# A change to a kernel

A Trainium2 kernel in Tile for eight cores. Each change is traced through the code before it is run; then its result is given, and at the end why.

## The inputs

From the reference program:

~~~python
D_MODEL = 1024
BATCH = 1
SEQ = 512
DEPTH = 1
CHUNK = 64
N_META = 16
N_HEADS = 8
HEAD_DIM = 64
ATTN_WIDTH = N_HEADS * HEAD_DIM
Q_BLOCK = 128
POOL_WINDOWS = (2, 4, 8, 16)
POOL_GROUPS = len(POOL_WINDOWS)
POOL_WIDTH = D_MODEL // 2
POOL_GROUP_DIM = POOL_WIDTH // POOL_GROUPS
N_BRANCHES = 2
Q_OFF = 0
K_OFF = Q_OFF + ATTN_WIDTH
V_OFF = K_OFF + ATTN_WIDTH
F_OFF = V_OFF + ATTN_WIDTH
P_OFF = F_OFF + N_HEADS
G_OFF = P_OFF + POOL_WIDTH
IN_WIDTH = G_OFF + N_BRANCHES * D_MODEL
N_EXPERT_GROUPS = 4
EXPERTS_PER_GROUP = 8
EXPERT_HIDDEN = 256
TOP_K_EXPERTS = 2
RMS_EPS = 1e-6
kernel_name = "hybrid_fox_pool_hiermoe_block"
_drawn_inputs = setup_float32
def setup_float32(seed: int = 0) -> dict:
    key = jax.random.key(0)
    ks = jax.random.split(key, 20)
    f32 = jnp.float32
    D, G, E, F = D_MODEL, N_EXPERT_GROUPS, EXPERTS_PER_GROUP, EXPERT_HIDDEN
    nrm = lambda k, shape, fan_in: jax.random.normal(k, shape, f32) * (fan_in ** -0.5)
    return {
        "x": jax.random.normal(ks[0], (BATCH, SEQ, D), f32),
        "meta_tokens": jax.random.normal(ks[1], (N_META, D), f32),
        "norm_mix_g": 1.0 + 0.05 * jax.random.normal(ks[2], (DEPTH, D), f32),
        "w_in": nrm(ks[3], (DEPTH, D, IN_WIDTH), D),
        "b_forget": jax.random.uniform(ks[4], (DEPTH, N_HEADS), f32, 3.0, 6.0),
        "q_norm_g": 1.0 + 0.05 * jax.random.normal(ks[5], (DEPTH, HEAD_DIM), f32),
        "k_norm_g": 1.0 + 0.05 * jax.random.normal(ks[6], (DEPTH, HEAD_DIM), f32),
        "w_up_attn": nrm(ks[7], (DEPTH, ATTN_WIDTH, D), ATTN_WIDTH),
        "w_pool": nrm(ks[8], (DEPTH, POOL_GROUPS, POOL_GROUP_DIM, POOL_GROUP_DIM), POOL_GROUP_DIM),
        "pool_scale": 1.0 + 0.1 * jax.random.normal(ks[9], (DEPTH, POOL_WIDTH), f32),
        "w_up_pool": nrm(ks[10], (DEPTH, POOL_WIDTH, D), POOL_WIDTH),
        "w_out": nrm(ks[11], (DEPTH, D, D), D),
        "norm_ffn_g": 1.0 + 0.05 * jax.random.normal(ks[12], (DEPTH, D), f32),
        "w_group": nrm(ks[13], (DEPTH, D, G), D),
        "b_group": 0.01 * jax.random.normal(ks[14], (DEPTH, G), f32),
        "w_router": nrm(ks[15], (DEPTH, D, G * E), D),
        "b_router": 0.01 * jax.random.normal(ks[16], (DEPTH, G * E), f32),
        "w1": nrm(ks[17], (DEPTH, G, E, D, F), D),
        "w3": nrm(ks[18], (DEPTH, G, E, D, F), D),
        "w2": nrm(ks[19], (DEPTH, G, E, F, D), F),
    }
def setup_float32(seed=0):
    import zlib
    import numpy as np
    out = dict(_drawn_inputs(seed))
    spreads = {}
    factors = {'q_norm_g': 3.275, 'k_norm_g': 3.395, 'b_group': 3.49, 'b_router': 4.338}
    for name, (base, spread) in spreads.items():
        noise = np.random.default_rng([zlib.crc32(name.encode()), seed]).standard_normal(out[name].shape)
        drawn = base * np.exp(spread * noise) if base else spread * noise
        out[name] = __import__('jax').numpy.asarray(drawn.astype(out[name].dtype))
    for name, factor in factors.items():
        out[name] = (out[name] * factor).astype(out[name].dtype)
    return out
def setup_inputs():
    return {k: jnp.asarray(v).astype(jnp.bfloat16) for k, v in setup_float32(0).items()}
~~~

## The kernel

This version passes the check below.

~~~python
import numpy as np
import ml_dtypes
from concourse import mybir
import concourse.bass as bass
from concourse.libnrt import PhysicalAddress, get_dma_mask_from_physical, logical_to_physical_core_id
BF = mybir.dt.bfloat16
F32 = mybir.dt.float32
I32 = mybir.dt.int32
ALU = mybir.AluOpType
ACT = mybir.ActivationFunctionType
AX = mybir.AxisListType
CHIP = [list(range(8))]
CAP = 64
EPS = 1e-6
def input_shard_spec():
    ex = (None, ("core_a", "core_b"), "hbm", None, None)
    return {"w1": ex, "w3": ex, "w2": ex}
def _const_table():
    p = np.arange(128)[:, None]
    f = np.arange(128)[None, :]
    ident = (p == f).astype(np.float32)
    mask = np.where(f > p, -1e30, 0.0)
    tri_inc = (p <= f).astype(np.float32)
    halfsum = (p % 64 == f % 64).astype(np.float32)
    tri_str = ((p < f % 64) & (p < 64)).astype(np.float32)
    iota = np.broadcast_to(np.arange(64)[None, :], (128, 64)).astype(np.float32)
    own = np.zeros((128, 2, 4), np.float32)
    for q in range(128):
        for pr in range(2):
            own[q, pr, 2 * pr + q // 64] = 1.0
    own = own.reshape(128, 8)
    return np.concatenate([ident, mask, tri_inc, halfsum, tri_str, iota, own], axis=1).astype(ml_dtypes.bfloat16)
def _band_table():
    out = np.zeros((8, 128, 3, 128), np.float32)
    p = np.arange(128)[:, None]
    f = np.arange(128)[None, :]
    for c in range(8):
        w = 2 ** (c // 2 + 1)
        d = f - p
        out[c, :, 0] = ((d >= 0) & (d < w)) / w - (d == 0)
        out[c, :, 1] = (d + 128 < w) / w
        dm = 16 + f - p
        out[c, :, 2] = ((dm < w) & (p < 16)) / w
    return out.reshape(8 * 128, 384).astype(ml_dtypes.bfloat16)
def _rank0(arm):
    node = arm.node_id_4
    me = arm.logical
    base = me - me % 8
    return me % 8, base, node
def collect(nc, tc, cc, sem, src, slots, whole):
    for arm in tc.SwitchCoreId([mybir.EngineType.Pool], n=512):
        rank, base, node = _rank0(arm)
        zero = logical_to_physical_core_id(base, node)
        if rank:
            pa = PhysicalAddress.from_phys(zero, node_id=node)
            cc.remote_dma(slots[rank], src, remote_sem=sem, pid=pa.pnc, routing_id=pa.rid,
                          dma_engine_mask=get_dma_mask_from_physical(arm.pa.phys, zero))
        else:
            total = sum(bin(get_dma_mask_from_physical(logical_to_physical_core_id(base + r, node), zero)).count("1") for r in range(1, 8))
            cc.wait_inc(sem, total, acquire=[whole])
def kernel(tc, ins, outs):
    nc = tc.nc
    out = outs[0]
    V, A, G, PE, SP = nc.vector, nc.scalar, nc.gpsimd, nc.tensor, nc.sync
    ctab_d = nc.inline_tensor(_const_table(), name="ctab")
    band_d = nc.inline_tensor(_band_table(), name="bandtab")
    with (
        tc.sbuf_pool(name="per", bufs=1) as per,
        tc.sbuf_pool(name="wk", bufs=2) as wk,
        tc.psum_pool(name="ps1", bufs=6) as ps1,
        tc.psum_pool(name="ps2", bufs=1) as ps2,
        tc.manual_schedule(),
    ):
        def T(shape, dt, name):
            return per.tile(shape, dt, name=name)
        def bank(shape, dt, name):
            return ps1.tile(shape, dt, name=name, tag="b1")
        def bank2(shape, dt, name):
            return ps2.tile(shape, dt, name=name, tag="b2")
        A.preload_act_table_set("natural_log_exp_and_others")
        R = range
        ctab = T([128, 712], BF, "ctab")
        xm = T([16, 1024], BF, "xm")
        xt = T([128, 4, 1024], BF, "xt")
        pv = T([128, 12], BF, "pv")
        gq = T([128, 2, 64], BF, "gq")
        A.dma_start(out=ctab[:, 0:128], in_=ctab_d[:, 0:128])
        A.dma_start(out=xm[:], in_=ins["meta_tokens"][:, :])
        for j in R(4):
            SP.dma_start(out=xt[:, j, :], in_=ins["x"][0, 128 * j:128 * j + 128, :])
        pid = SP.partition_id()
        with nc.allow_non_contiguous_dma(reason="gain vectors"):
            G.dma_start(out=pv[:, 0:8], in_=ins["norm_mix_g"][0, :].rearrange("(a p) -> p a", p=128))
            G.dma_start(out=gq[:, 0, :], in_=ins["q_norm_g"][0:1, :].partition_broadcast(128))
            G.dma_start(out=gq[:, 1, :], in_=ins["k_norm_g"][0:1, :].partition_broadcast(128))
        ident = ctab[:, 0:128]
        maskn = ctab[:, 128:256]
        iota = ctab[:, 640:704]
        own = ctab[:, 704:712].rearrange("p (a b) -> p a b", a=2)
        wq = T([128, 8, 257], BF, "wq")
        wg = T([128, 8, 2, 128], BF, "wg")
        bfg = T([128, 1], BF, "bfg")
        band = T([128, 3, 128], BF, "band")
        xo = T([128, 512], BF, "xo")
        w_in = ins["w_in"][0].rearrange("(a p) n -> p a n", p=128)
        with nc.allow_non_contiguous_dma(reason="column slices"):
            for n, o in enumerate((0, 512, 1024, 1544)):
                SP.dma_start(out=wq[:, :, 64 * n:64 * n + 64], in_=w_in[:, :, bass.ds(o + pid * 64, 64)])
            SP.dma_start(out=wq[:, :, 256:257], in_=w_in[:, :, bass.ds(1536 + pid, 1)])
            SP.dma_start(out=bfg[:], in_=ins["b_forget"][0:1, bass.ds(pid, 1)].partition_broadcast(128))
            SP.dma_start(out=ctab[:, 128:712], in_=ctab_d[:, 128:712])
            for n, o in enumerate((2056, 3080)):
                SP.dma_start(out=wg[:, :, n, :], in_=w_in[:, :, bass.ds(o + pid * 128, 128)])
            SP.dma_start(out=band[:].rearrange("p a b -> p (a b)"), in_=band_d[bass.ds(pid * 128, 128), :])
            for h in R(2):
                SP.dma_start(out=xo[64 * h:64 * h + 64, :], in_=ins["x"][0, bass.ds(pid * 64, 64), 512 * h:512 * h + 512])
        WA = T([128, 4, 1024], BF, "WA")
        WU = T([128, 4, 1024], BF, "WU")
        WP = T([128, 4, 4, 128], BF, "WP")
        WO = T([128, 8, 1024], BF, "WO")
        w13 = T([128, 4, 8, 512], BF, "w13")
        w2 = T([128, 4, 2, 1024], BF, "w2")
        wgr = T([128, 8, 36], BF, "wgr")
        g2 = T([128, 512], BF, "g2")
        brt = T([128, 36], BF, "brt")
        G.memset(WP[:], 0.0)
        wpf = ins["w_pool"][0].rearrange("g c d -> (g c) d")
        SP.dma_start(out=WU[:], in_=ins["w_up_pool"][0].rearrange("(a p) d -> p a d", p=128))
        for c in R(8):
            SP.dma_start(out=WP[16 * c:16 * c + 16, :, c // 2, :], in_=wpf[64 * c:64 * c + 64, :].rearrange("(j i) d -> i j d", i=16))
        with nc.allow_non_contiguous_dma(reason="small router weights"):
            SP.dma_start(out=pv[:, 8:12], in_=ins["pool_scale"][0, :].rearrange("(a p) -> p a", p=128))
        for c in R(8):
            SP.dma_start(out=WA[16 * c:16 * c + 16], in_=ins["w_up_attn"][0, 64 * c:64 * c + 64, :].rearrange("(j i) d -> i j d", i=16))
        def loadO(a):
            SP.dma_start(out=WO[:, 2 * a:2 * a + 2], in_=ins["w_out"][0, 256 * a:256 * a + 256].rearrange("(a p) d -> p a d", p=128))
        def load1(e):
            SP.dma_start(out=w13[:, e, :, 0:256], in_=ins["w1"][0, 0, e].rearrange("(a p) f -> p a f", p=128))
        def load3(e):
            SP.dma_start(out=w13[:, e, :, 256:512], in_=ins["w3"][0, 0, e].rearrange("(a p) f -> p a f", p=128))
        def load2(e):
            SP.dma_start(out=w2[:, e], in_=ins["w2"][0, 0, e].rearrange("(a p) d -> p a d", p=128))
        def hold(*aps):
            for ap in aps:
                G.memset(ap, 0.0)
        loadO(0)
        loadO(1)
        warm = T([128, 512], BF, "warm")
        V.memset(warm[:], 0.0)
        def spin(n):
            wps_ = bank([128, 512], F32, "spin")
            for k in R(n):
                PE.matmul(wps_[:], lhsT=warm[:, 0:128], rhs=warm[:], start=True, stop=True)
        spin(8)
        onesf = T([128, 128], F32, "onesf")
        V.memset(onesf[:], 1.0)
        onesb = T([128, 128], BF, "onesb")
        V.memset(onesb[:], 1.0)
        ss = T([128, 5], F32, "ss")
        V.memset(ss[:], 1024.0)
        sp = T([128, 9], F32, "sp")
        V.memset(sp[:], 0.0)
        s2 = T([128, 5, 2], F32, "s2")
        V.memset(s2[:], 64.0)
        zf = T([128, 5], F32, "zf")
        V.memset(zf[:], 0.0)
        qB = T([66, 512], BF, "qB")
        V.memset(qB[64:66, :], 1.0)
        mkz = T([128, 15, 4], BF, "mkz")
        V.memset(mkz[:], 0.0)
        mhalf = T([128, 1], F32, "mhalf")
        V.memset(mhalf[:], -0.5)
        gm1 = T([128, 8], F32, "gm1")
        G.tensor_scalar(gm1[:], pv[:, 0:8], -1.0, None, op0=ALU.add)
        Gb = T([128, 64], F32, "Gb")
        G.tensor_tensor(Gb[:], gq[:, 0, :], gq[:, 1, :], op=ALU.mult)
        G.tensor_scalar(Gb[:], Gb[:], 0.125, None, op0=ALU.mult)
        wS = T([128, 8, 257], BF, "wS")
        for n in R(2):
            G.tensor_tensor(wS[:, :, 64 * n:64 * n + 64], wq[:, :, 64 * n:64 * n + 64], gm1[:].unsqueeze(2).to_broadcast((128, 8, 64)), op=ALU.mult)
        trif = T([128, 128], F32, "trif")
        G.tensor_copy(trif[:], ctab[:, 256:384])
        bff = T([128, 1], F32, "bff")
        G.tensor_copy(bff[:], bfg[:])
        xT = T([128, 8, 528], BF, "xT")
        junk = T([128, 1024], BF, "junk")
        def xpose(j):
            n = 16 if j == 0 else 128
            src = xm if j == 0 else xt[:, j - 1, :]
            tp = bank([128, 8, n], BF, f"tp{j}")
            for dk in R(8):
                PE.transpose(tp[:, dk, :], src[0:n, 128 * dk:128 * dk + 128], ident[0:n, 0:n])
            c0 = 0 if j == 0 else 16 + 128 * (j - 1)
            V.tensor_copy(xT[:, :, c0:c0 + n], tp[:])
            A.activation(junk[0:n, :], src[0:n, :], ACT.Square, accum_out=ss[0:n, j:j + 1])
        for j in R(5):
            xpose(j)
        for n in R(2, 4):
            V.tensor_tensor(wS[:, :, 64 * n:64 * n + 64], wq[:, :, 64 * n:64 * n + 64], pv[:, 0:8].unsqueeze(2).to_broadcast((128, 8, 64)), op=ALU.mult)
        V.tensor_tensor(wS[:, :, 256], wq[:, :, 256], pv[:, 0:8], op=ALU.mult)
        ms = T([128, 5], F32, "ms")
        V.tensor_scalar(ms[:], ss[:], 1.0 / 1024, EPS, op0=ALU.mult, op1=ALU.add)
        epsv = T([128, 5], F32, "epsv")
        V.tensor_scalar(epsv[:], ms[:], EPS, None, op0=ALU.mult)
        lnm = T([128, 5], F32, "lnm")
        A.activation(lnm[:], ms[:], ACT.Ln)
        r1 = T([128, 5], F32, "r1")
        A.activation(r1[:], lnm[:], ACT.Exp, scale=-0.5)
        rhl = T([128, 4, 2], BF, "rhl")
        V.tensor_copy(rhl[:, :, 0], r1[:, 1:5])
        V.tensor_tensor(rhl[:, :, 1], r1[:, 1:5], rhl[:, :, 0], op=ALU.subtract)
        for n in R(2):
            G.tensor_tensor(wg[:, :, n, :], wg[:, :, n, :], pv[:, 0:8].unsqueeze(2).to_broadcast((128, 8, 128)), op=ALU.mult)
        qx = T([128, 5, 128], BF, "qx")
        kx = T([128, 5, 128], BF, "kx")
        kf = T([128, 5, 66], BF, "kf")
        vu = T([128, 5, 128], BF, "vu")
        s3t = ps2.tile([128, 1024], F32, name="s3t")
        PP = {}
        def cols(j):
            return (16, 0) if j == 0 else (128, 16 + 128 * (j - 1))
        def projA(j):
            n, c0 = cols(j)
            pp = s3t if j == 4 else bank([128, 512], F32, f"proj{j}")
            PP[j] = pp
            for dk in R(8):
                PE.matmul(pp[0:n, 0:128], lhsT=xT[:, dk, c0:c0 + n], rhs=wq[:, dk, 0:128], start=dk == 0, stop=False)
        def projB(j):
            n, c0 = cols(j)
            pp = PP[j]
            for dk in R(8):
                PE.matmul(pp[0:n, 0:128], lhsT=xT[:, dk, c0:c0 + n], rhs=wS[:, dk, 0:128], start=False, stop=dk == 7)
            for dk in R(8):
                PE.matmul(pp[0:n, 128:257], lhsT=xT[:, dk, c0:c0 + n], rhs=wS[:, dk, 128:257], start=dk == 0, stop=dk == 7)
        tq = T([128, 4, 64], F32, "tq")
        def stage1(j):
            n, c0 = cols(j)
            pp = PP[j]
            sq = wk.tile([128, 2, 64], F32, name="sq")
            A.activation(sq[0:n], pp[0:n, 0:128].rearrange("p (a b) -> p a b", a=2), ACT.Square)
            V.tensor_scalar(zf[0:n, j:j + 1], pp[0:n, 256:257], r1[0:n, j:j + 1], bff[0:n, :], op0=ALU.mult, op1=ALU.add)
            if j:
                V.tensor_tensor(tq[:, j - 1, :], pp[:, 0:64], Gb[:], op=ALU.mult)
            V.tensor_reduce(s2[0:n, j, :], sq[0:n], axis=AX.X, op=ALU.add)
        def vucp(j):
            n, c0 = cols(j)
            A.activation(vu[0:n, j, :], PP[j][0:n, 128:256], ACT.Copy, scale=r1[0:n, j:j + 1])
        s3 = T([128, 5, 2], F32, "s3")
        rq = T([128, 5, 2], F32, "rq")
        ez = T([128, 5], F32, "ez")
        nz = T([128, 5], F32, "nz")
        def batch(a, b):
            V.scalar_tensor_tensor(s3[:, a:b], s2[:, a:b], 1.0 / 64, epsv[:, a:b].unsqueeze(2).to_broadcast((128, b - a, 2)), op0=ALU.mult, op1=ALU.add)
            V.scalar_tensor_tensor(ez[:, a:b], zf[:, a:b], -1.0, zf[:, a:b], op0=ALU.mult, op1=ALU.min)
            V.tensor_scalar(nz[:, a:b], zf[:, a:b], -1.0, 0.0, op0=ALU.mult, op1=ALU.max)
            A.activation(s3[:, a:b], s3[:, a:b], ACT.Ln)
            A.activation(ez[:, a:b], ez[:, a:b], ACT.Exp)
            A.activation(rq[:, a:b], s3[:, a:b], ACT.Exp, scale=-0.5)
            A.activation(ez[:, a:b], ez[:, a:b], ACT.Ln, bias=1.0)
            if a == 0:
                V.tensor_tensor(sp[0:16, 4:5], nz[0:16, 0:1], ez[0:16, 0:1], op=ALU.add)
            a_ = max(a, 1)
            V.tensor_tensor(sp[:, 4 + a_:4 + b], nz[:, a_:b], ez[:, a_:b], op=ALU.add)
        def stage2(j):
            n, c0 = cols(j)
            pp = PP[j]
            A.activation(kx[0:n, j, :].rearrange("p (a b) -> p a b", a=2), pp[0:n, 64:128].unsqueeze(1).to_broadcast((n, 2, 64)), ACT.Copy, scale=rq[0:n, j, 1:2])
            if j:
                A.activation(qx[:, j, 0:64], tq[:, j - 1, :], ACT.Copy, scale=rq[:, j, 0:1])
                qf = wk.tile([128, 64], F32, name="qf")
                G.tensor_scalar(qf[:], tq[:, j - 1, :], rq[:, j, 0:1], None, op0=ALU.mult)
                G.tensor_tensor(qx[:, j, 64:128], qf[:], qx[:, j, 0:64], op=ALU.subtract)
            V.scalar_tensor_tensor(kf[0:n, j, 0:64], pp[0:n, 64:128], rq[0:n, j, 1:2], kx[0:n, j, 0:64], op0=ALU.mult, op1=ALU.subtract)
        QA = T([128, 512], BF, "QA")
        kA = T([128, 528], BF, "kA")
        kB = T([66, 528], BF, "kB")
        CP = {}
        pre = T([128, 2], F32, "pre")
        def cum(a, b):
            cps = bank([128, 8], F32, f"cps{a}")
            CP[a] = cps
            PE.matmul(cps[:, a:b], lhsT=trif[:], rhs=sp[:, 4 + a:4 + b], start=True, stop=False)
            if a == 0:
                for k in R(1, b):
                    PE.matmul(cps[:, a:b], lhsT=onesf[:], rhs=sp[:, 4 + a - k:4 + b - k], start=False, stop=k == b - 1)
                V.tensor_reduce(pre[:, 0:1], sp[:, 4:7], axis=AX.X, op=ALU.add)
            else:
                V.tensor_tensor(pre[:, 1:2], pre[:, 0:1], sp[:, 7:8], op=ALU.add)
                PE.matmul(cps[:, a:b], lhsT=onesf[:], rhs=pre[:], start=False, stop=True)
        def cumcp(a, b):
            cps = CP[a]
            V.tensor_copy(kf[:, a:b, 64], cps[:, a:b])
            V.tensor_tensor(kf[:, a:b, 65], cps[:, a:b], kf[:, a:b, 64], op=ALU.subtract)
        TR = {}
        def tr_mm(a, b):
            q0, q1 = cols(max(a, 1))[1] - 16, cols(b)[1] - 16
            k0, k1 = cols(a)[1], cols(b)[1]
            t1 = bank([128, 272], BF, f"tka{a}")
            t2 = bank([128, 2, 272], BF, f"tqb{a}")
            for j in R(a, b):
                n, c0 = cols(j)
                PE.transpose(t1[:, c0 - k0:c0 - k0 + n], kx[0:n, j, :], ident[0:n, 0:n])
                if j:
                    PE.transpose(t2[:, 0, c0 - 16 - q0:c0 - 16 - q0 + n], qx[:, j, :], ident)
                PE.transpose(t2[0:66, 1, c0 - k0:c0 - k0 + n], kf[0:n, j, :], ident[0:n, 0:n])
            TR[a] = (q0, q1, k0, k1, t1, t2)
        def tr_ev(a, b):
            q0, q1, k0, k1, t1, t2 = TR[a]
            if a == 0:
                A.copy(kA[:, k0:k1], t1[:, 0:k1 - k0])
            V.tensor_copy(QA[:, q0:q1], t2[:, 0, 0:q1 - q0])
            V.tensor_copy(kB[:, k0:k1], t2[0:66, 1, 0:k1 - k0])
            V.tensor_copy(qB[0:64, q0:q1], QA[0:64, q0:q1])
        sA = T([64, 8, 64], BF, "sA")
        sAf = sA[:].rearrange("p s t -> p (s t)")
        ST = {}
        def scores(i):
            nk = 16 + 128 * (i + 1)
            sps = s3t if i == 3 else bank([128, 512], F32, f"s{i}")
            qs = slice(128 * i, 128 * i + 128)
            for a, b in ((0, min(nk, 512)), (512, nk)):
                if a < b:
                    PE.matmul(sps[:, a:b], lhsT=QA[:, qs], rhs=kA[:, a:b], start=True, stop=False)
                    PE.matmul(sps[:, a:b], lhsT=qB[:, qs], rhs=kB[:, a:b], start=False, stop=True)
            if nk > 512:
                PE.matmul(sps[:, 400:512], lhsT=ident, rhs=maskn[:, 0:112], start=False, stop=True, skip_group_check=True)
                PE.matmul(sps[:, 512:nk], lhsT=ident, rhs=maskn[:, 112:128], start=False, stop=True, skip_group_check=True)
            else:
                PE.matmul(sps[:, nk - 128:nk], lhsT=ident, rhs=maskn, start=False, stop=True, skip_group_check=True)
            mneg = wk.tile([128, 1], F32, name="mneg", bufs=4)
            V.tensor_reduce(mneg[:], sps[:, 0:nk], axis=AX.X, op=ALU.max, negate=True)
            P = wk.tile([128, 528], BF, name="P", bufs=4)
            sm = wk.tile([128, 1], F32, name="sm", bufs=4)
            A.activation(P[:, 0:nk], sps[:, 0:nk], ACT.Exp, bias=mneg[:], accum_out=sm[:])
            ST[i] = (P, sm)
        DG, PTP = {}, {}
        def norm(i):
            rs = wk.tile([128, 1], F32, name="rs")
            V.reciprocal(rs[:], ST[i][1][:])
            DG[i] = wk.tile([128, 128], BF, name="dg", bufs=4)
            V.tensor_scalar(DG[i][:], ident, rs[:], None, op0=ALU.mult)
        def pmm(i):
            P, dg = ST[i][0], DG[i]
            k = (i + 1) // 2
            ptA = bank([128, 3, 128], F32, f"ptA{i}")
            ptB = bank([128, 2, 128], F32, f"ptB{i}")
            PTP[i] = (ptA, ptB)
            PE.matmul(ptA[0:16, 2, :], lhsT=P[:, 0:16], rhs=dg[:], start=True, stop=True)
            for b in R(i + 1):
                PE.matmul(ptA[:, b, :] if b < k else ptB[:, b - k, :], lhsT=P[:, 16 + 128 * b:144 + 128 * b], rhs=dg[:], start=True, stop=True)
        def pev(i):
            k = (i + 1) // 2
            ptA, ptB = PTP[i]
            PT = wk.tile([128, 5, 128], BF, name="PT", bufs=4)
            A.copy(PT[0:16, 4, :], ptA[0:16, 2, :])
            if k:
                A.copy(PT[:, 0:k, :], ptA[:, 0:k, :])
            V.tensor_copy(PT[:, k:i + 1, :], ptB[:, 0:i + 1 - k, :])
            ST[i] = PT
        OP = {}
        def outs_mm(i):
            PT = ST[i]
            ops = bank([64, 128], F32, f"o{i}")
            PE.matmul(ops[:], lhsT=vu[0:16, 0, 0:64], rhs=PT[0:16, 4, :], start=True, stop=False)
            for b in R(i + 1):
                PE.matmul(ops[:], lhsT=vu[:, b + 1, 0:64], rhs=PT[:, b, :], start=False, stop=b == i)
            OP[i] = ops
        def outs_ev(i):
            V.tensor_scalar(sAf[:, 128 * i:128 * i + 128], OP[i][:], 0.5, None, op0=ALU.mult)
        gate = T([128, 8, 2, 64], BF, "gate")
        rbc = T([128, 512], F32, "rbc")
        GP = {}
        rrow = T([2, 512], BF, "rrow")
        RB = []
        def rbcast():
            rp = bank([2, 512], BF, "rp")
            for j in R(4):
                PE.transpose(rp[:, 128 * j:128 * j + 128], rhl[:, j, :], ident)
            V.tensor_copy(rrow[:], rp[:])
        def rbcast2():
            rps = bank([128, 512], F32, "rps")
            PE.matmul(rps[:], lhsT=onesb[0:2, :], rhs=rrow[:], start=True, stop=True)
            RB.append(rps)
        def rbcast3():
            V.tensor_copy(rbc[:], RB[0][:])
        def gmm(b, d0, d1):
            if d0 == 0:
                GP[b] = bank([128, 512], F32, f"gp{b}")
            for dk in R(d0, d1):
                PE.matmul(GP[b][:], lhsT=wg[:, dk, b, :], rhs=xT[:, dk, 16:528], start=dk == 0, stop=dk == 7)
        def gev(b):
            zg = wk.tile([128, 512], F32, name="zg", bufs=1)
            V.tensor_tensor(zg[:], GP[b][:], rbc[:], op=ALU.mult)
            A.activation(gate[:, :, b, :], zg[:].rearrange("p (s t) -> p s t", s=8), ACT.Tanh, scale=0.5)
        sB = T([64, 8, 64], BF, "sB")
        def pooling():
            mx = bank([64, 512], F32, "mx")
            for j in R(1, 5):
                dst = mx[:, 128 * j - 128:128 * j]
                PE.matmul(dst, lhsT=vu[:, j, 64:128], rhs=band[:, 0, :], start=True, stop=False)
                if j == 1:
                    PE.matmul(dst, lhsT=vu[0:16, 0, 64:128], rhs=band[0:16, 2, :], start=False, stop=True)
                else:
                    PE.matmul(dst, lhsT=vu[:, j - 1, 64:128], rhs=band[:, 1, :], start=False, stop=True)
            A.copy(sB[:].rearrange("p s t -> p (s t)"), mx[:])
        gR = T([128, 8, 2, 64], BF, "gR")
        aR = T([128, 4, 64], BF, "aR")
        bR = T([128, 4, 64], BF, "bR")
        for j in R(5):
            projA(j)
        projB(0)
        rbcast()
        projB(1)
        stage1(0)
        vucp(0)
        projB(2)
        stage1(1)
        vucp(1)
        projB(3)
        stage1(2)
        vucp(2)
        batch(0, 3)
        projB(4)
        cum(0, 3)
        rbcast2()
        stage1(3)
        stage2(0)
        stage2(1)
        stage1(4)
        stage2(2)
        cumcp(0, 3)
        gmm(0, 0, 4)
        tr_mm(0, 3)
        batch(3, 5)
        cum(3, 5)
        gmm(0, 4, 8)
        tr_ev(0, 3)
        stage2(3)
        stage2(4)
        cumcp(3, 5)
        vucp(3)
        vucp(4)
        scores(0)
        tr_mm(3, 5)
        A.copy(kA[:, TR[3][2]:TR[3][3]], TR[3][4][:, 0:256])
        scores(1)
        pooling()
        cc1 = tc.collective(replica_groups=CHIP, shared_outs=[gR[:], bR[:], aR[:]], sems=3)
        cc = cc1.__enter__()
        inc_b = cc.remote_dma_broadcast_einops(bR[:], sB[:], remote_sem=cc.sems[1],
                                               rearrange="R (j p) S t -> S (R p) j t", sizes={"p": 16})
        hold(WO[0:1, 4:8:2, 0:1])
        for h in R(2):
            SP.dma_start(out=g2[64 * h:64 * h + 64, :], in_=ins["norm_ffn_g"][0:1, 512 * h:512 * h + 512].partition_broadcast(64))
        with nc.allow_non_contiguous_dma(reason="small router weights"):
            SP.dma_start(out=wgr[:, :, 0:4], in_=ins["w_group"][0].rearrange("(a p) e -> p a e", p=128))
            SP.dma_start(out=wgr[:, :, 4:36], in_=ins["w_router"][0].rearrange("(a p) e -> p a e", p=128))
            SP.dma_start(out=brt[:, 0:4], in_=ins["b_group"][0:1, :].partition_broadcast(128))
            SP.dma_start(out=brt[:, 4:36], in_=ins["b_router"][0:1, :].partition_broadcast(128))
        loadO(2)
        loadO(3)
        load1(0)
        tr_ev(3, 5)
        norm(0)
        norm(1)
        scores(2)
        scores(3)
        pmm(0)
        pmm(1)
        pev(0)
        pev(1)
        gmm(1, 0, 4)
        norm(2)
        pmm(2)
        outs_mm(0)
        outs_mm(1)
        norm(3)
        pmm(3)
        A.preload_act_table_set("exp_and_others")
        rbcast3()
        outs_ev(0)
        outs_ev(1)
        pev(2)
        pev(3)
        gev(0)
        cc.wait_inc(cc.sems[1], inc_b, acquire=[bR[:]])
        wps = bank([128, 4, 64], F32, "wps")
        for g in R(4):
            for j in R(4):
                PE.matmul(wps[:, g, :], lhsT=WP[:, j, g, :], rhs=bR[:, j, :], start=j == 0, stop=j == 3)
        yp = T([128, 4, 64], BF, "yp")
        V.scalar_tensor_tensor(yp[:], wps[:], 0.5, pv[:, 8:12].unsqueeze(2).to_broadcast((128, 4, 64)), op0=ALU.mult, op1=ALU.mult)
        gmm(1, 4, 8)
        gev(1)
        outs_mm(2)
        outs_mm(3)
        outs_ev(2)
        outs_ev(3)
        inc_g = cc.remote_dma_broadcast_einops(gR[:].rearrange("p r b t -> p r (b t)"), gate[:].rearrange("p s b t -> p s (b t)"),
                                               remote_sem=cc.sems[0], rearrange="R p S f -> S p R f")
        inc_a = cc.remote_dma_broadcast_einops(aR[:], sA[:], remote_sem=cc.sems[2],
                                               rearrange="R (j p) S t -> S (R p) j t", sizes={"p": 16})
        hold(w13[0:1, 0, 0, 256:257], w13[0:1, 1, 0, 0:512:256])
        load3(0)
        load1(1)
        load3(1)
        yp_ps = bank([128, 8, 64], F32, "yp_ps")
        for m in R(8):
            for j in R(4):
                PE.matmul(yp_ps[:, m, :], lhsT=WU[:, j, 128 * m:128 * m + 128], rhs=yp[:, j, :], start=j == 0, stop=j == 3)
        halff = T([128, 128], F32, "halff")
        G.tensor_copy(halff[:], ctab[:, 384:512])
        cc.wait_inc(cc.sems[2], inc_a, acquire=[aR[:]])
        cc.wait_inc(cc.sems[0], inc_g, acquire=[gR[:]])
        cc1.__exit__(None, None, None)
        gb = T([128, 8, 64], F32, "gb")
        V.scalar_tensor_tensor(gb[:], gR[:, :, 1, :], 1.0, yp_ps[:], op0=ALU.add, op1=ALU.mult)
        hps = [bank([128, 256], F32, f"hps{c}") for c in R(2)]
        for c in R(2):
            for h in R(2):
                PE.matmul(hps[c][64 * h:64 * h + 64, :], lhsT=ident[:, 64 * h:64 * h + 64], rhs=xo[:, 256 * c:256 * c + 256], start=True, stop=False)
        ga = rbc[:].rearrange("p (m t) -> p m t", m=8)
        mg = T([128, 8, 64], BF, "mg")
        for q in R(2):
            ya_ps = bank([128, 4, 64], F32, f"ya{q}")
            for m in R(4):
                for j in R(4):
                    PE.matmul(ya_ps[:, m, :], lhsT=WA[:, j, 128 * (4 * q + m):128 * (4 * q + m) + 128], rhs=aR[:, j, :], start=j == 0, stop=j == 3)
            qs = slice(4 * q, 4 * q + 4)
            V.scalar_tensor_tensor(ga[:, qs, :], gR[:, qs, 0, :], 1.0, ya_ps[:], op0=ALU.add, op1=ALU.mult)
            V.tensor_tensor(mg[:, qs, :], ga[:, qs, :], gb[:, qs, :], op=ALU.add)
        for c in R(2):
            for dk in R(8):
                for h in R(2):
                    o = 512 * h + 256 * c
                    PE.matmul(hps[c][64 * h:64 * h + 64, :], lhsT=mg[:, dk, :], rhs=WO[:, dk, o:o + 256],
                              start=False, stop=dk == 7)
        hg = T([128, 512], BF, "hg")
        ss2 = T([128, 2], F32, "ss2")
        V.tensor_tensor(hg[:, 0:256], hps[0][:], g2[:, 0:256], op=ALU.mult)
        for c in R(2):
            A.activation(junk[:, 0:256], hps[c][:], ACT.Square, accum_out=ss2[:, c:c + 1])
        V.tensor_tensor(hg[:, 256:512], hps[1][:], g2[:, 256:512], op=ALU.mult)
        hnR = T([128, 2, 8, 256], BF, "hnR")
        mR = mkz[:, 7:15, :]
        cR = T([128, 8, 5], F32, "cR")
        cc2 = tc.collective(replica_groups=CHIP, shared_outs=[hnR[:], mkz[:], cR[:]], sems=4)
        cc = cc2.__enter__()
        inc_h = cc.remote_dma_broadcast_einops(hnR[:, 0], hg[:, 0:256], remote_sem=cc.sems[0], repeat="R p f -> S p R f")
        inc_h2 = cc.remote_dma_broadcast_einops(hnR[:, 1], hg[:, 256:512], remote_sem=cc.sems[3], repeat="R p f -> S p R f")
        hold(w13[0:1, 2, 0, 0:1])
        load1(2)
        sps2 = bank([128, 1], F32, "sps2")
        htp = [bank([128, 2, 128], BF, f"htp{c}") for c in R(2)]
        for c in R(4):
            PE.transpose(htp[c // 2][:, c % 2, :], hg[:, 128 * c:128 * c + 128], ident)
        for c in R(2):
            PE.matmul(sps2[:], lhsT=halff[:], rhs=ss2[:, c:c + 1], start=c == 0, stop=c == 1)
        hT = T([128, 4, 128], BF, "hT")
        A.copy(hT[:, 0:2, :], htp[0][:])
        ms2 = T([128, 1], F32, "ms2")
        V.tensor_scalar(ms2[:], sps2[:], 1.0 / 1024, EPS, op0=ALU.mult, op1=ALU.add)
        V.tensor_copy(hT[:, 2:4, :], htp[1][:])
        r2 = T([128, 1], F32, "r2")
        G.tensor_tensor(r2[:], ms2[:], mhalf[:], op=ALU.pow)
        lgp = bank([128, 36], F32, "lgp")
        for h in R(2):
            for c in R(4):
                for u in R(2):
                    PE.matmul(lgp[64 * u:64 * u + 64, :], lhsT=hT[:, c, 64 * h:64 * h + 64], rhs=wgr[:, 4 * h + c, :],
                              start=h + c == 0, stop=h + c == 4)
        lg = T([128, 36], F32, "lg")
        V.scalar_tensor_tensor(lg[:], lgp[:], r2[:], brt[:], op0=ALU.mult, op1=ALU.add)
        gmx = T([128, 1], F32, "gmx")
        V.tensor_reduce(gmx[:], lg[:, 0:4], axis=AX.X, op=ALU.max)
        pen = T([128, 4], F32, "pen")
        V.tensor_scalar(pen[:], lg[:, 0:4], gmx[:], -1e30, op0=ALU.is_lt, op1=ALU.mult)
        em = T([128, 4, 8], F32, "em")
        V.tensor_tensor(em[:], lg[:, 4:36].rearrange("p (g e) -> p g e", g=4), pen[:].unsqueeze(2).to_broadcast((128, 4, 8)), op=ALU.add)
        emf = em[:].rearrange("p g e -> p (g e)")
        t8 = T([128, 8], F32, "t8")
        V.max(t8[:], emf)
        mks = T([128, 8, 4], BF, "mks")
        mksf = mks[:].rearrange("p s e -> p (s e)")
        V.tensor_scalar(mksf, emf, t8[:, 1:2], None, op0=ALU.is_ge)
        inc_m = cc.remote_dma_broadcast_einops(mR, mks[:], remote_sem=cc.sems[1], rearrange="R p S e -> S p R e")
        hold(w13[0:1, 2, 0, 256:257], w13[0:1, 3, 0, 0:512:256])
        load3(2)
        load1(3)
        load3(3)
        gmn = T([128, 1], F32, "gmn")
        V.tensor_scalar(gmn[:], gmx[:], -1.0, None, op0=ALU.mult)
        nm1 = T([128, 1], F32, "nm1")
        V.tensor_scalar(nm1[:], t8[:, 0:1], -1.0, None, op0=ALU.mult)
        ge = T([128, 4], F32, "ge")
        gs = T([128, 1], F32, "gs")
        A.activation(ge[:], lg[:, 0:4], ACT.Exp, bias=gmn[:], accum_out=gs[:])
        ee = T([128, 32], F32, "ee")
        A.activation(ee[:], emf, ACT.Exp, bias=nm1[:])
        A.preload_act_table_set("silu_and_others")
        h2 = T([128, 512], F32, "h2")
        for c in R(2):
            A.copy(h2[:, 256 * c:256 * c + 256], hps[c][:])
        spin(6)
        cc.wait_inc(cc.sems[1], inc_m, acquire=[mR])
        tristr = ctab[:, 512:640]
        pps = bank([128, 8, 4], F32, "pps")
        PE.matmul(pps[:], lhsT=tristr[0:64, :], rhs=mkz[0:64, 7:15, :], start=True, stop=False)
        for k in R(1, 8):
            PE.matmul(pps[:], lhsT=onesb[0:64, :], rhs=mkz[0:64, 7 - k:15 - k, :], start=False, stop=k == 7)
        ninv = T([128, 8, 4], F32, "ninv")
        V.tensor_scalar(ninv[:], mR, -4096.0, 4096.0, op0=ALU.mult, op1=ALU.add)
        pos = T([128, 8, 4], F32, "pos")
        posb0 = T([128, 8, 4], BF, "posb0")
        V.tensor_tensor(posb0[:], pps[:], ninv[:], op=ALU.add)
        V.tensor_tensor(pos[:], pps[:], ninv[:], op=ALU.add)
        spin(4)
        cc.wait_inc(cc.sems[0], inc_h, acquire=[hnR[:, 0]])
        cc.wait_inc(cc.sems[3], inc_h2, acquire=[hnR[:, 1]])
        flag = T([64, 1], I32, "flag")
        tot = T([64, 4], F32, "tot")
        nover = {}
        def overflow():
            V.tensor_tensor(tot[32:64], pos[32:64, 7, :], ninv[32:64, 7, :], op=ALU.subtract)
            V.tensor_tensor(tot[32:64], tot[32:64], mR[32:64, 7, :], op=ALU.add)
            V.tensor_reduce(flag[32:64], tot[32:64], axis=AX.X, op=ALU.max)
        ys = xt[:].rearrange("p a b -> p (a b)").rearrange("p (q s f) -> p q s f", q=2, s=8)
        cwb_ = T([128, 8, 5], BF, "cwb")
        def weights():
            cw = T([128, 32], F32, "cw")
            cs = T([128, 1], F32, "cs")
            V.scalar_tensor_tensor(cw[:], ee[:], 1.0, mksf, op0=ALU.mult, op1=ALU.mult, accum_out=cs[:])
            den = T([128, 1], F32, "den")
            V.tensor_tensor(den[:], gs[:], cs[:], op=ALU.mult)
            rden = T([128, 1], F32, "rden")
            V.reciprocal(rden[:], den[:])
            cmb = T([128, 8, 5], F32, "cmb")
            V.tensor_scalar(cmb[:, :, 0:4], cw[:].rearrange("p (s e) -> p s e", e=4), rden[:], None, op0=ALU.mult)
            V.tensor_copy(cmb[:, :, 4:5], r2[:].unsqueeze(1).to_broadcast((128, 8, 1)))
            inc_c = cc.remote_dma_broadcast_einops(cR[:], cmb[:], remote_sem=cc.sems[2], rearrange="R p S e -> S p R e")
            hold(w2[0:1, :, 0, 0:1])
            for e in R(4):
                load2(e)
            cc.wait_inc(cc.sems[2], inc_c, acquire=[cR[:]])
            cc2.__exit__(None, None, None)
            return cwb_
        def moe_pass(k):
            sel = wk.tile([128, 8, 256], BF, name="sel", bufs=1)
            for r in R(8):
                if r == 6:
                    for e in R(4):
                        G.tensor_scalar(sel[:, r, 64 * e:64 * e + 64], iota, pos[:, r, e:e + 1], None, op0=ALU.is_equal)
                else:
                    V.tensor_tensor(sel[:, r, :].rearrange("p (e s) -> p e s", e=4), iota.unsqueeze(1).to_broadcast((128, 4, 64)),
                                    posb0[:, r, :].unsqueeze(2).to_broadcast((128, 4, 64)), op=ALU.is_equal)
            if k == 0:
                overflow()
            cwb = weights() if k == 0 else cwb_
            gx = wk.tile([128, 8, 256], BF, name="gx", bufs=1)
            ga_ = [[bank([128, 256], F32, f"ga{c}{h}") for h in R(2)] for c in R(2)]
            for r in R(8):
                for c in R(2):
                    for h in R(2):
                        PE.matmul(ga_[c][h][:], lhsT=hnR[64 * h:64 * h + 64, 0, r, 128 * c:128 * c + 128],
                                  rhs=sel[64 * h:64 * h + 64, r, :], start=r == 0, stop=r == 7)
            for c in R(2):
                V.tensor_copy(gx[:, c, :], ga_[c][0][:])
                A.copy(gx[:, 4 + c, :], ga_[c][1][:])
            if k == 0:
                V.tensor_copy(cwb[:], cR[:])
            gp_ = [bank([128, 2, 256], F32, f"gp{h}") for h in R(2)]
            for c in R(2):
                for r in R(8):
                    for h in R(2):
                        PE.matmul(gp_[h][:, c, :], lhsT=hnR[64 * h:64 * h + 64, 1, r, 128 * c:128 * c + 128],
                                  rhs=sel[64 * h:64 * h + 64, r, :], start=r == 0, stop=r == 7)
            V.tensor_copy(gx[:, 2:4, :], gp_[0][:])
            A.copy(gx[:, 6:8, :], gp_[1][:])
            hp = {}
            def ffn1(pr):
                hp[pr] = bank([128, 512], F32, f"hp{pr}")
                for n, dk in enumerate((0, 1, 4, 5, 2, 3, 6, 7)):
                    for u in R(2):
                        e = 2 * pr + u
                        PE.matmul(hp[pr][64 * u:64 * u + 64, :], lhsT=gx[:, dk, 64 * e:64 * e + 64], rhs=w13[:, e, dk, :], start=n == 0, stop=n == 7)
            cwp = bank([128, 2, 5], F32, "cwp")
            stp = bank([128, 2, 8, 64], BF, "stp")
            def slotw():
                for pr in R(2):
                    for r in R(8):
                        PE.matmul(cwp[:, pr, :], lhsT=sel[0:64, r, 128 * pr:128 * pr + 128], rhs=cwb[0:64, r, :], start=r == 0, stop=r == 7)
            def slott():
                for pr in R(2):
                    for r in R(8):
                        PE.transpose(stp[:, pr, r, :], sel[0:64, r, 128 * pr:128 * pr + 128], ident[0:64, 0:64])
                A.copy(st[:], stp[:])
            ffn1(0)
            slotw()
            rr = wk.tile([128, 2], F32, name="rr")
            V.tensor_copy(rr[:], cwp[:, :, 4])
            co = wk.tile([128, 2, 4], F32, name="co")
            V.tensor_tensor(co[:], cwp[:, :, 0:4], own, op=ALU.mult)
            cws = wk.tile([128, 2], F32, name="cws")
            V.tensor_reduce(cws[:], co[:], axis=AX.X, op=ALU.add)
            V.tensor_tensor(cws[:], cws[:], rr[:], op=ALU.mult)
            st = wk.tile([128, 2, 8, 64], BF, name="st", bufs=1)
            vT = {}
            def act(pr):
                sl = wk.tile([128, 256], F32, name="sl")
                A.activation(sl[:], hp[pr][:, 0:256], ACT.Silu, scale=rr[:, pr:pr + 1])
                vv = wk.tile([128, 256], BF, name="vv")
                V.scalar_tensor_tensor(vv[:], sl[:], cws[:, pr:pr + 1], hp[pr][:, 256:512], op0=ALU.mult, op1=ALU.mult)
                return vv
            def vtr(pr, vv):
                vtp = bank([128, 2, 128], BF, f"vtp{pr}")
                for f in R(2):
                    PE.transpose(vtp[:, f, :], vv[:, 128 * f:128 * f + 128], ident)
                vT[pr] = wk.tile([128, 2, 128], BF, name="vT")
                V.tensor_copy(vT[pr][:], vtp[:])
            y = wk.tile([128, 2, 2, 2, 256], BF, name="y", bufs=1)
            def ffn2(q, pr):
                yps = bank([128, 2, 256], F32, f"y{q}{pr}")
                for h in R(2):
                    for f in R(2):
                        for u in R(2):
                            e = 2 * pr + u
                            o = 512 * h + 256 * q
                            PE.matmul(yps[64 * u:64 * u + 64, h, :], lhsT=vT[pr][:, f, 64 * u:64 * u + 64],
                                      rhs=w2[:, e, f, o:o + 256], start=f == 0, stop=f == 1)
                if pr:
                    V.tensor_copy(y[:, q, pr], yps[:])
                else:
                    A.copy(y[:, q, pr], yps[:])
            def scat(q):
                for sp_ in R(4):
                    zp = bank([128, 2, 256], F32, f"z{q}{sp_}")
                    for s in R(2):
                        for pr in R(2):
                            for h in R(2):
                                PE.matmul(zp[64 * h:64 * h + 64, s, :], lhsT=st[:, pr, 2 * sp_ + s, :], rhs=y[:, q, pr, h, :], start=pr == 0, stop=pr == 1)
                    dst = ys[:, q, 2 * sp_:2 * sp_ + 2, :]
                    if sp_ % 2:
                        V.tensor_copy(dst, zp[:])
                    else:
                        A.copy(dst, zp[:])
            if k == 0:
                nover[0] = nc.values_load(flag[63:64, 0:1], engines=[mybir.EngineType.Pool, mybir.EngineType.Activation, mybir.EngineType.PE, mybir.EngineType.DVE, mybir.EngineType.SP],
                                          min_val=0, max_val=512)
            vv0 = act(0)
            ffn1(1)
            vtr(0, vv0)
            vv1 = act(1)
            slott()
            ffn2(0, 0)
            vtr(1, vv1)
            ffn2(1, 0)
            ffn2(0, 1)
            ffn2(1, 1)
            return scat
        def dense_rest():
            wo = T([64, 8, 4], F32, "wo")
            V.scalar_tensor_tensor(wo[:], pos[0:64], float(CAP), cR[0:64, :, 0:4], op0=ALU.is_ge, op1=ALU.mult)
            V.tensor_tensor(wo[:], wo[:], cR[0:64, :, 4:5].to_broadcast((64, 8, 4)), op=ALU.mult)
            with tc.For_i(0, 8) as r:
                hx = junk[:, 512:1024].rearrange("p (q f) -> p q f", q=2)
                for q in R(2):
                    G.tensor_copy(hx[:, q, :], hnR[:, q, bass.ds(r, 1), :].rearrange("p a b -> p (a b)"))
                xp = bank([128, 8, 64], BF, "xp")
                for h in R(2):
                    hs = slice(64 * h, 64 * h + 64)
                    for q in R(2):
                        for c in R(2):
                            PE.transpose(xp[:, 4 * h + 2 * q + c, :], hx[hs, q, 128 * c:128 * c + 128], ident[hs, hs])
                xr = wk.tile([128, 8, 64], BF, name="gx", bufs=1)
                V.tensor_copy(xr[:], xp[:])
                for e in R(4):
                    hd = bank([64, 512], F32, "hd")
                    for dk in R(8):
                        PE.matmul(hd[:], lhsT=xr[:, dk, :], rhs=w13[:, e, dk, :], start=dk == 0, stop=dk == 7)
                    sd = wk.tile([64, 256], F32, name="sl")
                    A.activation(sd[:], hd[:, 0:256], ACT.Silu, scale=cR[0:64, bass.ds(r, 1), 4])
                    vd = wk.tile([64, 256], BF, name="vv")
                    V.scalar_tensor_tensor(vd[:], sd[:], wo[:, bass.ds(r, 1), e], hd[:, 256:512], op0=ALU.mult, op1=ALU.mult)
                    vp = bank([128, 2, 64], BF, "vp")
                    for f in R(2):
                        PE.transpose(vp[:, f, :], vd[:, 128 * f:128 * f + 128], ident[0:64, 0:64])
                    vt = wk.tile([128, 2, 64], BF, name="vT")
                    V.tensor_copy(vt[:], vp[:])
                    yd = bank([128, 512], F32, "yd")
                    for h in R(2):
                        for f in R(2):
                            PE.matmul(yd[64 * h:64 * h + 64, :], lhsT=vt[:, f, :], rhs=w2[:, e, f, 512 * h:512 * h + 512], start=f == 0, stop=f == 1)
                    zx = junk[:, 0:512].rearrange("p (q f) -> p q f", q=2)
                    V.tensor_copy(zx, yd[:].rearrange("p (q f) -> p q f", q=2))
                    for q in R(2):
                        dst = ys[:, q, bass.ds(r, 1), :].rearrange("p a b -> p (a b)")
                        G.tensor_tensor(dst, dst, zx[:, q, :], op=ALU.add)
        scat = moe_pass(0)
        yR = T([128, 2, 8, 256], BF, "yR")
        finR = xT[:].rearrange("p a b -> p (a b)")[:, 0:4096].rearrange("p (q a b) -> p q a b", q=2, a=8)
        cc3 = tc.collective(replica_groups=CHIP, shared_outs=[yR[:], xT[:]], sems=4)
        cc = cc3.__enter__()
        inc = [0] * 4
        for q in R(2):
            scat(q)
        with tc.If(nover[0] > CAP):
            dense_rest()
        spin(3)
        for q in R(2):
            inc[q] = cc.remote_dma_broadcast_einops(yR[:, q], ys[:, q], remote_sem=cc.sems[q], rearrange="R p S f -> S p R f")
        oh = out[0].rearrange("(r t) (h q f) -> h q t r f", r=8, h=2, q=2)
        fin = T([128, 2, 256], BF, "fin")
        for q in R(2):
            cc.wait_inc(cc.sems[q], inc[q], acquire=[yR[:, q]])
            fps = bank([128, 256], F32, f"fps{q}")
            for r in R(8):
                PE.matmul(fps[:], lhsT=ident, rhs=yR[:, q, r, :], start=r == 0, stop=r == 7)
            V.tensor_tensor(fin[:, q, :], fps[:], h2[:, 256 * q:256 * q + 256], op=ALU.add)
            if q == 0:
                spin(3)
            collect(nc, tc, cc, cc.sems[2 + q], fin[:, q, :], [finR[:, q, r, :] for r in R(8)], finR[:, q])
            for h in R(2):
                hs = slice(64 * h, 64 * h + 64)
                (SP if h else A).dma_start(out=oh[h, q][:, 1:8], in_=finR[hs, q, 1:8, :])
                (SP if h else A).dma_start(out=oh[h, q][:, 0], in_=fin[hs, q, :])
        cc3.__exit__(None, None, None)
~~~

## The check

Each version is built for the chip and then run in the instruction-level simulator with its race detector on. The run must end, and the outputs must be finite and agree with the reference within bounds. A version can fail by a data race, a semaphore race, a deadlock, NaN or inf, wrong values, a read of memory that it has not written, or a refusal by the build. The simulator fills memory that was never written with NaN and refuses most reads of bytes that still belong to an earlier tile. Tile gives a tile its slot at its first write; tiles of one tag take their slots in the order in which the code first writes them, while other ready work may be reordered; a deadlock over slots is found when the kernel is built. The race detector takes semaphore waits and drains, with what follows from them, as order. Queue order serves between TensorE's matmuls and transposes, except in the row-tile case below; on another engine it does not order a compute instruction's write after an earlier compute instruction's read, whatever the distance. It also counts as data races, when nothing orders them, two engines on one PSUM bank and 32-partition quadrant, reads included; two matmuls from different row tiles of one tiling mode into one bank and quadrant; and two Pool instructions in which different Q7 cores both read or both write the same 16 partitions, the cores being counted from each operand's start partition. A wait on an engine's compute instruction covers its earlier compute instructions. Most reads of SBUF or PSUM bytes last written under another tensor's name are refused, padding included.

## Change 1, to the kernel above

~~~diff
--- before.py
+++ after.py
@@ -10,7 +10,7 @@
 ACT = mybir.ActivationFunctionType
 AX = mybir.AxisListType
 CHIP = [list(range(8))]
-CAP = 64
+CAP = 24
 EPS = 1e-6
 def input_shard_spec():
     ex = (None, ("core_a", "core_b"), "hbm", None, None)
@@ -23,7 +23,7 @@
     tri_inc = (p <= f).astype(np.float32)
     halfsum = (p % 64 == f % 64).astype(np.float32)
     tri_str = ((p < f % 64) & (p < 64)).astype(np.float32)
-    iota = np.broadcast_to(np.arange(64)[None, :], (128, 64)).astype(np.float32)
+    iota = np.broadcast_to(np.where(np.arange(64) < 24, np.arange(64), -5)[None, :], (128, 64)).astype(np.float32)
     own = np.zeros((128, 2, 4), np.float32)
     for q in range(128):
         for pr in range(2):
~~~

### Trace

1. Hunks. (a) `CAP = 64` becomes 24; it is used in `float(CAP)` inside `dense_rest` and in `tc.If(nover[0] > CAP)`. (b) `iota` in `_const_table` keeps 64 columns, now 0..23 followed by forty entries of -5. It lands in `ctab[:, 640:704]` and is read only by `sel`. No tag, semaphore, shape or allocation changes.

2. Does -5 ever match in `sel`? `pos` is `pps + ninv`, with `pps` a count from 0 to 511 and `ninv` either 0 or 4096. Every value is at least 0, and `posb0` rounds only values above 256, so columns 24..63 of each expert are zero. Both -5 and 0..23 are exact in bf16, so this closes.

3. Do empty slots give anything bad? Zero `sel` columns give zero `gx` and zero `cwp`, hence `rr = 0`, `cws = 0`, Silu(0) = 0, `vv = 0` and `y = 0`. `stp` transposes zeros. The matmuls write every column, so nothing is left unwritten. Slots 24..63 contribute finite zeros.

4. Is the split exact? Slots take `pos` 0..23. The dense path takes `pos >= 24` through `wo = (pos >= CAP) * cR`. Unchosen tokens have `pos >= 4096`, but their `cR` weight is 0 because `cw` multiplies by `mksf`. No token is dropped or counted twice.

5. Which way does the branch go? Each of 512 tokens picks 2 of 32 experts (`t8[:, 1:2]` after the group mask), so the mean load is 512*2/32 = 32. `flag[63]` is the maximum over a core's four experts of exclusive prefix plus own mask, which is the full count. With small biases a core's maximum lies well above 24. At 64 the branch was plausibly skipped; at 24 at least one core must enter it, because all maxima at most 24 would allow only 32*24 = 768 of 1024 picks. `dense_rest` therefore runs for certain.

6. Trace `dense_rest`, trip r = 0. `hx` is `junk[:, 512:1024]`, filled by two Pool copies from `hnR[:, q, 0, :]`, both starting at partition 0, so the Q7 cores match. Then `xp = bank([128, 8, 64], BF, "xp")` takes 8*64*2 = 1024 bytes per partition, inside one 2 KiB bank. The transposes run:
 - h = 0: `hx[0:64, q, ...]` with `ident[0:64, 0:64]` writes `xp[:, 0..3, :]`, K = 64 from partition 0.
 - h = 1: `hx[64:128, q, ...]` with `ident[64:128, 64:128]` writes `xp[:, 4..7, :]`, K = 64 from partition 64.

7. Are those two row tiles of one mode? The Trainium skill's TensorE page sets the row tile from where the operands start in SBUF, so the 64-row tiles sit at 0 and 64. Each output covers partitions 0..127, all four quadrants of the same bank. The skill's PSUM page says different row tiles may not access one bank at the same time, and that software must synchronise them.

8. Does a wait separate h = 0 from h = 1? Transposes with h = 0 wait for the Pool copies of q = 0 and q = 1. Those with h = 1 read the same copies, so no new wait arises. No other engine touches `xp` until `V.tensor_copy(xr[:], xp[:])`. Only queue order stands between them, and the check does not accept that across row tiles. Disjoint columns do not help, since the conflict is by bank and quadrant. The question stays open as a race.

9. Does the always-run code share this form? `ga_[c][h]` and `gp_[h]` give each h its own bank; `slotw` and `slott` use only rows 0:64; `hps`, `zp` and `yps` contract over 128 rows and differ by column tile. Only `xp` mixes rows.

10. Remaining dense lines. `4 * h + 2 * q + c` matches the `w13` chunk order 512h+256q+128c. `vp` uses rows 0:64 only. `yd` contracts over 128 rows into column halves. `zx` occupies `junk[:, 0:512]`, apart from `hx`. `ys` was fully written by both `scat(q)` calls. The arithmetic looks right, with no unwritten read. Trips 3 and 7 repeat the `xp` pattern.

11. Weighing. The arithmetic of the change is consistent, but it drives execution into a branch whose first PE block puts two row tiles into one PSUM bank with nothing between them. That is met in the first loop trip on every schedule, before any output comparison. The forecast is a data race on `xp`; the doubt is whether the detector treats these transposes as row-tiled matmuls.

Verdict before the run: it fails with a data race (chance of passing: 14 in 100).

### Result

The version failed with a data race.

~~~text
concourse.bass_interp.WorkerRaceCondition: Worker process crashed during simulation: 1 (exit code 1), 2 (exit code 1), 3 (exit code 1), 4 (exit code 1), 5 (exit code 1), 6 (exit code 1), 7 (exit code 1), 8 (exit code 1)
Worker 1 raised bass_rust.PsumBankConflict: PSUM bank conflict (core 0): PE WRITE(xp_1329) and the earlier PE WRITE(xp_1329) both use PSUM bank 3, partitions 0-31, and nothing orders them: the earlier instruction is PE instruction #1287 and engine PE is only synchronized with PE instructions through #1199. PSUM collision: two Tensor Engine matmuls from different row tiles (stationary operands at SBUF partitions 0 and 64, tiling mode 64x128) write the same PSUM bank quadrant (partitions 0-127 and 0-127) without ordering. The PE array runs different row tiles of one tiling mode concurrently; on  [cut]
Prior Instruction I-1333 :  PE Matmult out=[dt.bfloat16@xp_1329_set+192:[[512, 128], [1, 64]]] in=[dt.bfloat16@ctab_109_set:[[712, 64], [1, 64]], dt.bfloat16@junk_214_set+896:[[1024, 64], [1, 128]]] start_tensor_calc=True stop_tensor_calc=True is_transpose=True tile_size=(64, 128) tile_position=(0, 0) ldweights=False  layer=timed_kernel
Current Instruction I-1334 :  PE Matmult out=[dt.bfloat16@xp_1329_set+256:[[512, 128], [1, 64]]] in=[dt.bfloat16@ctab_109_set+45632:[[712, 64], [1, 64]], dt.bfloat16@junk_214_set+66048:[[1024, 64], [1, 128]]] start_tensor_calc=True stop_tensor_calc=True is_transpose=True tile_size=(64, 128) tile_position=(64, 0) ldweights=False  layer=timed_kernel
Prior Instruction Traceback:
File "kernel.py", line 807, in kernel
dense_rest()
File "kernel.py", line 773, in dense_rest
PE.transpose(xp[:, 4 * h + 2 * q + c, :], hx[hs, q, 128 * c:128 * c + 128], ident[hs, hs])
~~~

## Trying a fix

Step 8 found this fault. I-1333 is the last h = 0 transpose, xp+192, tile_position (0, 0). I-1334 is the first for h = 1, xp+256, tile_position (64, 0). PSUM bank 3 is the shared bank. The message is cut after "on". Each half needs its own bank.

~~~diff
--- before.py
+++ after.py
@@ -766,12 +766,13 @@
                 for q in R(2):
                     G.tensor_copy(hx[:, q, :], hnR[:, q, bass.ds(r, 1), :].rearrange("p a b -> p (a b)"))
-                xp = bank([128, 8, 64], BF, "xp")
+                xp = [bank([128, 4, 64], BF, f"xp{h}") for h in R(2)]
                 for h in R(2):
                     hs = slice(64 * h, 64 * h + 64)
                     for q in R(2):
                         for c in R(2):
-                            PE.transpose(xp[:, 4 * h + 2 * q + c, :], hx[hs, q, 128 * c:128 * c + 128], ident[hs, hs])
+                            PE.transpose(xp[h][:, 2 * q + c, :], hx[hs, q, 128 * c:128 * c + 128], ident[hs, hs])
                 xr = wk.tile([128, 8, 64], BF, name="gx", bufs=1)
-                V.tensor_copy(xr[:], xp[:])
+                for h in R(2):
+                    V.tensor_copy(xr[:, 4 * h:4 * h + 4, :], xp[h][:])
                 for e in R(4):
                     hd = bank([64, 512], F32, "hd")
~~~

Two live tiles never share a bank, so the two row tiles write apart, and the copies keep chunk order 4 * h + 2 * q + c. Tag b1 has six slots, and PSUM stays at eight banks. Reuse passes through the copies' waits. The remaining risk is a fault later in dense_rest, which the first stop may have hidden; its arithmetic and its other PSUM tiles recount cleanly. Chance of passing: 85 in 100.

The patched version passed the check.

The run confirms that separate banks for the two halves of `xp` close the race and that no second fault in the kernel stops the check; the patched version was not run on a chip. It cures the fault and adds no order between the row tiles. `CAP = 24` and the new `iota` stay whole. The price is one more tile of tag `b1` and one more copy per trip; the pool keeps its six slots. The code shows no other place to mend.

## Why change 1 failed

The Trainium skill's PSUM page gives the rule that decides the case: different row tiles may not access one PSUM bank at the same time, and software must order them. The lines also stand in the passing kernel, where likely `tc.If(nover[0] > CAP)` protected them, because with 64 the branch was not taken. On a chip such writes would be at risk: the page reports error 1004, or silently wrong sums, for matmuls of this form.

The trace in hindsight. The forecast was right. Steps 6 to 8 decided it, and they hold. Step 5 made the branch certain on at least one core, since 32*24 = 768 is below 512*2 = 1024. Step 9's "Only `xp` mixes rows" holds against `ga_`, `gp_`, `slotw`, `slott`, `hps`, `zp` and `yps`. The doubt left in step 11 is settled: the message lists `is_transpose=True` with `tile_size=(64, 128)`, so the detector treats transposes as row-tiled matmuls. Step 5's "plausibly skipped" at 64 was a guess, which the earlier pass makes likely. The split of steps 2 to 4 and the dense arithmetic of step 10 are borne out by the patched version, which leaves `CAP` and `iota` as the change set them.

To carry over. When a constant change makes a formerly skipped branch run, check that branch as new code; for TensorE, check that writes from different row tiles of one tiling mode do not share a PSUM bank and quadrant unless something beyond queue order separates them.
